# A change to a kernel

A Trainium2 kernel in raw Bass. Each change is traced through the code before it is run; then its result is given, and at the end why.

## The inputs

From the reference program:

~~~python
D_MODEL = 1024
BATCH = 1
SEQ = 512
DEPTH = 2
ATT_HEADS = 8
ATT_KV_GROUPS = 2
ATT_HPG = ATT_HEADS // ATT_KV_GROUPS
HEAD_DIM = 64
D_ATT = ATT_HEADS * HEAD_DIM
D_KV = ATT_KV_GROUPS * HEAD_DIM
N_BRANCH = 3
CMP_LEN = 32
CMP_STRIDE = 16
CMP_HIDDEN = 256
SLC_BLOCK = 64
SLC_TOPN = 16
WINDOW = 512
Q_BLOCK = 128
SEL_FORCE = 1.0e4
REL_BUCKETS = 32
REL_MAX_DIST = 128
GMLP_GROUPS = 4
GMLP_GROUP_DIM = 64
D_GMLP = GMLP_GROUPS * GMLP_GROUP_DIM
GMLP_CHUNK = 128
SSM_HEADS = 4
SSM_HEAD_DIM = 64
D_SSM = SSM_HEADS * SSM_HEAD_DIM
SSM_GROUPS = 2
SSM_STATE = 128
SSM_CONV = 4
SSM_CHUNK = 256
D_XBC = D_SSM + 2 * SSM_GROUPS * SSM_STATE
D_MIX = D_ATT + D_GMLP + D_SSM
D_ATT_IN = D_ATT + 6 * D_KV + ATT_HEADS * N_BRANCH
D_GMLP_IN = 2 * D_GMLP
D_SSM_IN = D_SSM + D_XBC + SSM_HEADS
D_IN = D_ATT_IN + D_GMLP_IN + D_SSM_IN
D_FF = 2816
N_SUB = 3
ALPHA = (2 * DEPTH) ** 0.25
BETA = (8 * DEPTH) ** -0.25
LN_EPS = 1e-5
_first_inputs = first_inputs
D_MIX_2 = D_MODEL
def setup_inputs(seed=0):
    out = dict(first_inputs(seed))
    for name, value in second_inputs(seed + 1).items():
        if name != "x":
            out[name + "_2"] = value
    return out
def setup_inputs(seed=0):
    import zlib
    import numpy as np
    out = dict(_drawn_inputs(seed))
    spreads = {}
    factors = {'dn_norm_g_2': 5.558, 'sc_norm_g_2': 3.063, 'norm2_g_2': 2.956, 'final_norm_g_2': 2.863}
    for name, (base, spread) in spreads.items():
        noise = np.random.default_rng([zlib.crc32(name.encode()), seed]).standard_normal(out[name].shape)
        drawn = base * np.exp(spread * noise) if base else spread * noise
        out[name] = __import__('jax').numpy.asarray(drawn.astype(out[name].dtype))
    for name, factor in factors.items():
        out[name] = (out[name] * factor).astype(out[name].dtype)
    return out
~~~

## The kernel

This version passes the check below. Parts that the changes do not touch are left out, as marked.

~~~python
import math
from collections import namedtuple
from contextlib import ExitStack, contextmanager
import numpy as np
import concourse.bass as bass
from concourse import mybir
F32 = mybir.dt.float32
F32R = mybir.dt.float32r
ALU = mybir.AluOpType
ACT = mybir.ActivationFunctionType
AX = mybir.AxisListType
P = 128
# ... lines 13 to 15 left out
DT = D // P
F = 2816
FT = F // P
# ... lines 19 to 36 left out
D_SSM, SH, SG, NSTATE, SCONV = 256, 4, 2, 128, 4
XBC_OFF = Z_OFF + D_SSM
D_XBC = D_SSM + 2 * SG * NSTATE
# ... lines 40 to 46 left out
SCW, SCCONV = 512, 3
# ... lines 48 to 76 left out
class Ahead:
    def __init__(self, nc, tag, load, slots=2, first=None, count=0):
        self.landed = [nc.alloc_semaphore(f"{tag}_ahead{s}") for s in range(slots)]
        self.load = lambda sp, *slots: load(sp, self.landed, *slots)
        self.first, self.count = first, count
    def first_high_act(self, act, M):
        act.wait_ge(self.landed[0], self.count)
# ... lines 84 to 86 left out
    def half_pe(self, pe, M, half, S=None):
# ... lines 88 to 108 left out
    return nc.inline_tensor(np.ascontiguousarray(value, np.float32), name=name).ap()
# ... lines 110 to 119 left out
def low_part(dve, low, value, high):
    return dve.tensor_tensor(low, value, high.bitcast(F32), ALU.subtract)
def keep_running(pe, M, bank, n):
    for _ in range(n):
        pe.matmul(M.ps[:, bank, 0:2 * P], M.ident[:], M.tri[:, 0:2 * P], start=True, stop=True)
# ... lines 125 to 132 left out
def setup(nc, M, I, ahead, hid):
# ... lines 134 to 137 left out
    with stage(nc, "setup", "consts tri_landed onehot x_landed rel_landed mask_row turned copied tape_ready tape_copied "
# ... lines 139 to 145 left out
        ada, part = sb("ada_chunks", 4, DT, T), sb("ada_part", 3, T)
# ... lines 147 to 171 left out
        def _(pool):
            for n, c in enumerate(order):
                for k in (0, 4):
                    pool.dma_start(ada[:, n, k:k + 4], I.ada_w[0].rearrange("(k p) n -> p k n", p=P)[:, k:k + 4, T * c:T * (c + 1)]
                                   ).then_inc(ada_landed[2 * n + k // 4], 16)
        @block.tensor
        def _(pe):
# ... lines 179 to 209 left out
            def ada_products(n):
                pe.wait_ge(ada_landed[2 * n + 1], 16)
                for k in range(on_dve(n), DT):
                    pe.matmul(row_bank(n), M.ccol[:, k:k + 1].to_broadcast([P, P]), ada[:, n, k, :], start=(k == on_dve(n)), stop=False)
# ... lines 214 to 245 left out
            for k in range(HALF, DT):
                if k > HALF:
                    keep_running(pe, M, 2, 1)
# ... lines 249 to 251 left out
        def _(act):
            act.wait_ge(S.c_landed, 16)
            act.activation(M.ccol[:], M.ccol[:], ACT.Silu).then_inc(S.c_ready, 1)
# ... lines 255 to 277 left out
        def _(dve):
# ... lines 279 to 281 left out
            def ada_chunk(n):
# ... lines 283 to 285 left out
                dve.tensor_scalar(part[:, n % 3, :], ada[:, n, 0, :], M.ccol[:, 0:1], None, ALU.mult).then_inc(S.ada_mac, 1)
                for k in range(1, on_dve(n)):
# ... lines 288 to 290 left out
                    dve.scalar_tensor_tensor(out=part[:, n % 3, :], in0=ada[:, n, k, :], scalar=M.ccol[:, k:k + 1],
# ... lines 292 to 306 left out
            def low(d):
                dve.wait_ge(S.h_high, d + 1)
                low_part(dve, M.h_low[:, d, :], h[:, d % 4, :], M.h_high[:, d, :]).then_inc(S.h_ready, 1)
# ... lines 310 to 322 left out
            for d in range(4):
                low(d)
# ... lines 325 to 329 left out
            for d in range(4, DT):
                value(d)
                if d > 4:
                    low(d - 1)
            low(DT - 1)
# ... lines 335 to 339 left out
        self.M, self.I, self.pieces = M, I, len(columns) * (DT // ADA_K)
# ... lines 341 to 379 left out
        M = self.M
# ... lines 381 to 433 left out
class Down:
    SLOTS = 4
    def __init__(self, nc, memory, tag, M, I, boundary, w_down, raw, rows_high, rows_low, following, gate=None, gate_there=False, extra=0, vec=None):
        sb = tensors(nc, memory, tag + "_")
        self.following, self.gate_there, self.extra = following, gate_there, extra
        self.nc, self.M, self.I, self.boundary = nc, M, I, boundary
        self.rows = w_down.rearrange("(f p) n -> f p n", p=P)
        self.n = self.rows.shape[0]
        self.raw, self.high, self.low = raw, rows_high, rows_low
# ... lines 443 to 445 left out
        count = {"ln": 2, "ln_rms": 3, "rms": 1, "final": 1}[boundary.kind]
        self.vec = [sb(f"vec{n}", D) for n in range(count)] if vec is None else [vec(n) for n in range(count)]
# ... lines 448 to 457 left out
        M, I, b = self.M, self.I, self.boundary
# ... lines 459 to 487 left out
    def low_dve(self, dve, S, f):
        return low_part(dve, self.low[f % self.SLOTS], self.raw[f % self.raws], self.high[f % self.SLOTS])
    def products(self, pe, i, f, act_parts, columns=range(2)):
        tokens = slice(i * P, (i + 1) * P)
        high, low = act_parts
        s = f % self.SLOTS
        for c in columns:
            cols = slice(c * T, (c + 1) * T)
            mm = product(pe, self.M.ps[:, 2 * i + c, :], (high[:, tokens], low[:, tokens]),
                         (self.high[s][:, cols], self.low[s][:, cols]), f == 0, f == self.n - 1)
        return mm
    def last_pe(self, pe, S, parts):
        first = self.n - self.SLOTS
        twice = self.boundary.kind == "ln_rms"
        for i in range(TT - 1):
            for f in range(first, self.n):
                if i == 0:
                    pe.wait_ge(S.rows_split, f + 1)
                mm = self.products(pe, i, f, parts(f))
                if f == first and i >= 2 and not twice:
                    self.turn_pe(pe, S, i - 2)
            mm.then_inc(S.y_ready, 1)
        for c in range(2):
            for f in range(first, self.n):
                mm = self.products(pe, TT - 1, f, parts(f), (c,))
            mm.then_inc(S.y_ready, 1)
            if c == 0:
# ... lines 515 to 520 stand in the diff
        if self.filled and i == TT - 2:
            pe.wait_ge(S.square_ready, 2 * (i + 1))
            keep_running(pe, self.M, 2 * i, self.filled[i])
        if self.filled and i == TT - 1:
            pe.wait_ge(S.h_low, 1)
            keep_running(pe, self.M, 0, self.filled[i])
        if i == TT - 1:
            pe.wait_ge(S.next_low, 1)
            pe.wait_ge(S.h_low, 2)
            self.following.half_pe(pe, self.M, 0)
        pe.wait_ge(S.h_ready, i + 1)
        for d in range(DT):
            if i == TT - 1 and d == HALF:
# ... lines 534 to 538 left out
    def square_act(self, act, S, i, column, bias=None):
        M = self.M
# ... lines 541 to 546 left out
        M = self.M
# ... lines 548 to 554 left out
        M, kind = self.M, self.boundary.kind
# ... lines 556 to 576 left out
        M = self.M
# ... lines 578 to 591 left out
        M = self.M
# ... lines 593 to 599 left out
        M = self.M
# ... lines 601 to 622 left out
        M = self.M
# ... lines 624 to 639 left out
        M, kind = self.M, self.boundary.kind
# ... lines 641 to 683 left out
        M = self.M
# ... lines 685 to 723 left out
        self.M, self.I, self.layer, self.sub = M, I, layer, sub
# ... lines 725 to 729 left out
        x, M = self.M.xr[:, i, :], self.M
# ... lines 731 to 744 left out
def ffn_ahead(nc, M, tag, w_gate, w_up):
    return Ahead(nc, tag, lambda sp, landed, *slots: [ffn_load(sp, M, landed, w_gate, w_up, s, s) for s in slots or range(2)], first=ffn_first, count=32)
def ffn(nc, M, I, tag, w_gate, w_up, w_down, boundary, mine, ahead=None, ada=None, residual=None, hid=None, carried=True):
    signals = ("wide_high wide_split projected silu_done hidden_done "
               "first_high first_split rows0_landed rows1_landed rows2_landed")
    signals += DOWN_SIGNALS + CARRY_SIGNALS + (ADA_SIGNALS if ada else "") + (RESIDUAL_SIGNALS if residual else "")
    with ExitStack() as memory, stage(nc, tag, signals, mine) as (block, S):
        sb, sr = tensors(nc, memory, tag + "_"), rounded(nc, memory, tag + "_")
        kept = hid is not None
        hid = hid if kept else sb("hid", FT, T)
# ... lines 755 to 764 left out
        if ada:
            ada.slots = rows[:, 0:2].rearrange("p s (k n) -> p s k n", k=ADA_K)
            ada.part, ada.sums = sb("ada_part", ADA_PARTS, T), sb("ada_sums", 72)
# ... lines 768 to 770 left out
        def _(sp):
            if res:
                res.load(sp, S)
            for f in range(2, FT):
# ... lines 775 to 779 left out
            if ada:
                ada.store(sp, S)
# ... lines 782 to 784 left out
            if ahead is not None:
                sp.wait_ge(S.wide_split, FT - 1)
                ahead.load(sp)
            for f in range(3, FT):
                down.load_rows(sp, S, f)
                if f == SPENT_ROW:
                    sp.wait_ge(S.rows_split, SPENT)
                    down.load_vectors(sp, S)
            if boundary.kind == "final":
                down.store_sp(sp, S)
        if ada:
            @block.gpsimd
            def _(pool):
                for n in range(ada.pieces):
# ... lines 799 to 805 stand in the diff
        def _(pe):
            for f in range(FT):
                s = f % 2
                high, low = view(w_high, s), view(w_low, s)
                bank = lambda which: M.ps[:, 2 * s + which, :]
                if ada and 1 <= f - 2 <= ada_last:
                    for c in ada_chunks(f - 2):
                        ada.columns_pe(pe, S, c)
                if f >= 2:
                    pe.wait_ge(S.hidden_done, f - 1)
                if f == 0:
                    if carried:
                        mine.half_pe(pe, M, 1, S)
                    else:
                        keep_running(pe, M, 2, 2)
                    for k in range(DT):
                        if k % HALF == 0:
                            pe.wait_ge(S.first_split, 1 + k // HALF)
                        mm = product(pe, bank(1), (high[:, 1, k], low[:, 1, k]), (M.h_high[:, k, :], M.h_low[:, k, :]), k == 0, k == DT - 1)
                else:
                    pe.wait_ge(S.wide_split, f)
                    for which in range(2):
                        for k in range(DT):
                            mm = product(pe, bank(which), (high[:, which, k], low[:, which, k]),
                                         (M.h_high[:, k, :], M.h_low[:, k, :]), k == 0, k == DT - 1)
                mm.then_inc(S.projected, 1)
                if ada and f == ada_last + 3:
                    ada.turn_pe(pe, S)
            pe.wait_ge(S.rows_split, 1)
            for i in (2, 3, 0, 1):
                if i == 0:
                    pe.wait_ge(S.hidden_done, FT)
                mm = down.products(pe, i, 0, (hid_high[:, 0], hid_low[:, 0]))
            mm.then_inc(S.down_done, 1)
            for f in range(1, FT - down.SLOTS):
# ... lines 841 to 846 left out
        def _(act):
# ... lines 848 to 852 left out
            def silu(f):
# ... lines 854 to 856 left out
                act.activation(sil[:, f % 2, :], M.ps[:, 2 * (f % 2), :], ACT.Silu).then_inc(S.silu_done, 1)
            def split_rows(f):
                if f == 0:
                    act.wait_ge(S.projected, FT - 1)
                if f == 2:
                    act.wait_ge(S.projected, FT)
# ... lines 863 to 870 left out
            for f in range(2, FT):
                silu(f - 2)
                split(f)
            silu(FT - 2)
            split_rows(0)
            split_rows(1)
            silu(FT - 1)
            act.wait_ge(S.hidden_done, FT)
            for f in range(2, FT):
# ... lines 880 to 882 left out
        def _(dve):
# ... lines 884 to 891 left out
            def low_rows(f):
                if f == 0:
                    dve.wait_ge(S.projected, FT - 1)
# ... lines 895 to 897 left out
            def ada_pieces(f):
                if ada and 1 <= f <= ada_last:
                    for n in range(ada_at[f - 1], ada_at[f]):
                        ada.sum(dve, S, n)
            if carried:
                carry_low(dve, S, M)
            for n, ks in enumerate(first_pieces):
                dve.wait_ge(S.first_high, n + 1)
                low_part(dve, view(w_low, 0)[:, 1, ks], view(M.raw, 0)[:, 1, ks], view(w_high, 0)[:, 1, ks]).then_inc(S.first_split, 1)
            split(1)
            for f in range(2, FT):
                hidden(f - 2)
                split(f)
                ada_pieces(f - 1)
                if ada and 1 <= f - 3 <= ada_last:
                    for c in ada_chunks(f - 3):
                        ada.columns_dve(dve, S, c)
                if res and 2 <= f < 2 + TT:
# ... lines 916 to 922 stand in the diff
            down.scale_dve(dve, S, 1)
            low_rows(0)
            down.scale_dve(dve, S, 2)
            low_rows(1)
            hidden(FT - 1)
            down.scale_dve(dve, S, 3)
            for f in range(2, FT):
                low_rows(f)
                if f + 2 < FT:
                    down.scale_dve(dve, S, f + 2)
            down.norm_dve(dve, S)
SPLIT_SIGNALS = " w0_landed w1_landed w_high w_split"
# ... lines 935 to 938 left out
def chunks_ahead(nc, M, tag, pieces):
    first = lambda M: M.raw[:, 0].rearrange("p (k n) -> p k n", k=DT)[:, :, 0:P]
    return Ahead(nc, tag, lambda sp, landed: [load_chunk(sp, M, landed, pieces, c) for c in range(2)], first=first, count=16 * len(pieces[0]))
class Chunks:
    WIDTH = 256
    FIRST = [slice(0, HALF), slice(HALF, DT)]
    def __init__(self, nc, memory, tag, M, pieces, landed):
        self.M, self.pieces, self.landed = M, pieces, landed
        self.raw = M.raw[:].rearrange("p s (k n) -> p s k n", k=DT)
        self.high, self.low = (rounded(nc, memory, tag + "_")(name, 2, DT, self.WIDTH) for name in ("w_high", "w_low"))
# ... lines 949 to 965 left out
    def first_low(self, dve, S):
        carry_low(dve, S, self.M)
        for n, ks in enumerate(self.FIRST):
            dve.wait_ge(S.first_high, n + 1)
            low_part(dve, self.low[:, 0, ks, P:2 * P], self.raw[:, 0, ks, P:2 * P], self.high[:, 0, ks, P:2 * P]).then_inc(S.first_split, 1)
# ... lines 971 to 974 left out
    def round_low(self, dve, S, c):
        dve.wait_ge(S.w_high, c)
        cols = slice(0, self.width[c])
        low_part(dve, self.low[:, c % 2, :, cols], self.raw[:, c % 2, :, cols], self.high[:, c % 2, :, cols]).then_inc(S.w_split, 1)
    def parts(self, c, k, cols):
        return self.high[:, c % 2, k, cols], self.low[:, c % 2, k, cols]
def project(nc, M, I, tag, chunks, tiles, others=(), mine=None, ahead=None, dve_steps=None, act_steps=None, residual=None, pe_steps=None,
            banks=8, more="", last_others=(), late_others=(), taps=(), residual_from=1):
    last_tile = [max(n for n, t in enumerate(tiles) if t[0] == c) for c in range(len(chunks))]
    engine_of = [t[3] for t in tiles]
    def evacuated(n):
        return engine_of[:n + 1].count(engine_of[n])
    signals = "product act_evacuated dve_evacuated taps_landed others_landed late_landed step_chain conv_done first_high first_split" + SPLIT_SIGNALS + CARRY_SIGNALS
    signals += (RESIDUAL_SIGNALS if residual else "") + more
    with ExitStack() as memory, stage(nc, tag, signals, mine) as (block, S):
        W = Chunks(nc, memory, tag, M, chunks, mine.landed)
        done = {"act": S.act_evacuated, "dve": S.dve_evacuated}
# ... lines 992 to 1017 left out
        def _(pe):
            for n, (c, cols, i, _, _) in enumerate(tiles):
# ... lines 1020 to 1023 left out
                if n >= banks:
                    pe.wait_ge(done[engine_of[n - banks]], evacuated(n - banks))
# ... lines 1026 to 1039 left out
        def _(act):
            W.first_high(act, S)
            W.round_high(act, S, 1)
            for n, (c, _, i, engine, evacuate) in enumerate(tiles):
                if engine == "act":
                    act.wait_ge(S.product, n + 1)
                    evacuate(act, M.ps[:, n % banks, :], i).then_inc(S.act_evacuated, 1)
# ... lines 1047 to 1112 left out
def mixer1_project(nc, M, A, I, l, mine, ahead, residual):
# ... lines 1114 to 1129 left out
    def turn_gates(pe, S):
        pe.wait_ge(S.act_evacuated, n_gate + 1)
# ... lines 1132 to 1140 left out
    def turn_values(b):
        def step(pe, S):
            pe.wait_ge(S.act_evacuated, by_act(n_values[b]))
# ... lines 1144 to 1182 left out
def mixer1_attend(nc, M, A, I, l, mine, ahead):
    chunks, tiles = mixer1_part(I.w_in[l], LATE), mixer1_tiles(A, LATE)
    pairs = [(i, a) for i in range(TT) for a in range(HPG)]
    N = len(pairs)
# ... lines 1187 to 1191 left out
    engine_of = [t[3] for t in tiles]
    def evacuated(n):
        return engine_of[:n + 1].count(engine_of[n])
    signals = ("scores biased shifted probs turned first_copied second_copied pv weights weights_turned weights_copied summed mixed norm_chain product act_evacuated dve_evacuated "
               "cleared conv_chain convolved dt_chain dt_size dt_exp dt_plus dt_ln first_high first_split "
               "placed half_used v_gelu v_chain var_ready root_ready sums_col ws_turned" + SPLIT_SIGNALS)
    with ExitStack() as memory, stage(nc, f"attn_{l}", signals, mine) as (block, S):
# ... lines 1199 to 1205 left out
        done = {"act": S.act_evacuated, "dve": S.dve_evacuated}
# ... lines 1207 to 1210 left out
        acc = A.silz[:].rearrange("p i n -> p (i n)").rearrange("p (r t) -> p r t", t=T)
# ... lines 1212 to 1228 left out
        def _(pe):
# ... lines 1230 to 1261 left out
            def turn_weights(p):
                pe.wait_ge(S.weights, p + 1)
                for b in range(2):
                    mm = pe.transpose(M.ps[:, 4 + p % 2, P * (2 + b):P * (3 + b)],
                                      weights[:, p % 2, b, :], M.ident[:])
                mm.then_inc(S.weights_turned, 1)
            def dense(half):
                for n, begin, end in (plan[half] if half < 2 * N else []):
# ... lines 1270 to 1272 left out
                    if begin == 0 and n >= 2:
                        pe.wait_ge(done[engine_of[n - 2]], evacuated(n - 2))
# ... lines 1275 to 1286 left out
            def first_compression(pairs):
                if 0 in pairs:
                    last = max(n for n in range(len(tiles)) if n % 2 == 0)
                    pe.wait_ge(done[engine_of[last]], evacuated(last))
# ... lines 1291 to 1297 left out
            def sums_col():
                pe.wait_ge(S.biased, 2 * N)
# ... lines 1300 to 1311 left out
            for p in range(N + 1):
                if p < N:
                    scores(2 * p)
                if p >= 1:
                    turn(2 * p - 2)
                dense(2 * p)
                if p < N:
                    scores(2 * p + 1)
                if p == N:
                    first_compression(range(PAIRS // 4, PAIRS // 2))
                if p >= 1:
                    values(2 * p - 2)
                    turn(2 * p - 1)
                dense(2 * p + 1)
# ... lines 1326 to 1335 stand in the diff
                if engine_of[n] == engine:
                    e.wait_ge(S.product, n + 1)
                    if n == first_silz:
                        e.wait_ge(S.convolved, XT)
                    tiles[n][4](e, M.ps[:, 6 + n % 2, :], tiles[n][2]).then_inc(done[engine], 1)
        def next_pieces(half):
            due = []
            for c in range(2, len(chunks)):
                begin = half_of[last_tile[c - 2]] + 1
                end = max(begin, start_of[first_tile[c]] - 1)
                due += [(c, q) for q in range(PIECES) if min(begin + q, end) == half]
            return due
        def piece(c, q):
            ks, cols = slice(q * DT // PIECES, (q + 1) * DT // PIECES), slice(0, W.width[c])
            return tuple(w[:, c % 2, ks, cols] for w in (W.high, W.low, W.raw))
        @block.scalar
        def _(act):
# ... lines 1353 to 1359 left out
            def copy(m):
                act.wait_ge(S.turned, 2 * m + 1)
                if m >= 2:
                    act.wait_ge(S.pv, m - 1)
                act.copy(turned[:, m % 2, 0, 0:keys(m)], M.ps[:, 2, 0:keys(m)]).then_inc(S.first_copied, 1)
            def copy_weights(p):
                act.wait_ge(S.weights_turned, p + 1)
                act.copy(weights[:, p % 2].rearrange("p b n -> p (b n)"), M.ps[:, 4 + p % 2, 2 * P:]).then_inc(S.weights_copied, 1)
            def dense(half):
                evacuate("act", act, half)
                for c, q in next_pieces(half):
                    high, _, raw = piece(c, q)
                    act.wait_ge(S.product, last_tile[c - 2] + 1)
                    act.wait_ge(W.landed[c % 2], W.landings[c])
                    act.copy(high, raw).then_inc(S.w_high, 1)
            act.wait_ge(W.landed[0], W.landings[0])
            for k in range(DT):
# ... lines 1377 to 1386 stand in the diff
                        W.round_high(act, S, 1)
                    if p == 1 and b == 0:
                        act.activation(A.a_neg[:], A.a_log[:], ACT.Exp)
                        act.wait_ge(S.dt_size, 1)
                        act.activation(A.dt_e[:], A.dt_e[:], ACT.Exp, scale=-1.0).then_inc(S.dt_exp, 1)
                    if p == 2 and b == 0:
                        act.wait_ge(S.dt_plus, 1)
                        act.activation(A.dt_ln[:], A.dt_u[:], ACT.Ln).then_inc(S.dt_ln, 1)
                    dense(2 * p + b)
                    if p == N - 2 and b == 1:
                        act.wait_ge(S.act_evacuated, evacuated(last_uv))
                        act.activation(A.uv[:, :, D_GMLP:], A.uv[:, :, D_GMLP:], ACT.Gelu_apprx_tanh).then_inc(S.v_gelu, 1)
                        act.activation(A.uv[:, :, 0:D_GMLP], A.uv[:, :, 0:D_GMLP], ACT.Gelu_apprx_tanh)
                    if p == N - 1 and b == 1:
# ... lines 1401 to 1412 stand in the diff
                i, a = tile_of(m)
                start = (TT - 1 - i) * P
                if m == 0:
                    dve.wait_ge(mine.landed[2], 16)
                dve.wait_ge(S.scores, m + 1)
                if m >= 3:
                    dve.wait_ge(S.turned, 2 * (m - 3) + 2)
                for g in range(GROUPS):
                    ins = dve.tensor_tensor_reduce(probs(m, g), M.ps[:, g, 0:keys(m)], A.bias_all[:, a + HPG * g, start:start + keys(m)],
                                                   1.0, FLOOR, ALU.add, ALU.max, top[:, m % 4, g:g + 1])
                ins.then_inc(S.biased, 1)
                dve.wait_ge(S.biased, m + 1)
                dve.tensor_scalar(shift[:, m % 4, :], top[:, m % 4, :], FLOOR, -1.0, ALU.max, ALU.mult).then_inc(S.shifted, 1)
            def copy(m):
                dve.wait_ge(S.turned, 2 * m + 2)
                if m >= 2:
                    dve.wait_ge(S.pv, m - 1)
                dve.tensor_copy(turned[:, m % 2, 1, 0:keys(m)], M.ps[:, 3, 0:keys(m)]).then_inc(S.second_copied, 1)
# ... lines 1431 to 1452 left out
            def dense(half):
                evacuate("dve", dve, half)
                for c, q in next_pieces(half):
                    high, low, raw = piece(c, q)
                    dve.wait_ge(S.w_high, split_count(c) - PIECES + q + 1)
                    low_part(dve, low, raw, high).then_inc(S.w_split, 1)
# ... lines 1459 to 1488 left out
            def center(i):
                v = A.uv[:, i, D_GMLP:]
                v_link(dve.scalar_tensor_tensor(out=v, in0=v, scalar=A.mv[:, i, 0:1], in1=A.ln_g[:], op0=ALU.subtract, op1=ALU.mult))
                dve.scalar_tensor_tensor(out=v, in0=v, scalar=A.rstd[:, i:i + 1], in1=A.ln_b[:], op0=ALU.mult, op1=ALU.add)
# ... lines 1493 to 1510 left out
            for k in range(DT):
                dve.wait_ge(S.first_high, k + 1)
                low_part(dve, W.low[:, 0, k], W.raw[:, 0, k], W.high[:, 0, k]).then_inc(S.first_split, 1)
            for p in range(N + 2):
                for b in range(2):
                    if p == N - 1 and b == 0:
                        statistics()
                    if p == N and b == 0:
                        reciprocals()
                        center(0)
                        center(1)
                    if p < N:
                        biased(2 * p + b)
                    if 1 <= p <= N:
                        copy(2 * p - 2 + b)
                    if 1 <= p <= N and b == 0:
                        weigh(p - 1)
                    if p == N - 1 and b == 0:
                        aggregates()
                    if p == N and b == 0:
                        center(2)
# ... lines 1532 to 1536 left out
                                                 op1=ALU.max).then_inc(S.dt_size, 1)
                    if p == 1 and b == 1:
                        dve.wait_ge(S.dt_exp, 1)
                        dve.tensor_scalar(A.dt_u[:], A.dt_e[:], 1.0, None, ALU.add).then_inc(S.dt_plus, 1)
                        dve.wait_ge(S.dt_plus, 1)
                        dt_link(dve.scalar_tensor_tensor(out=A.dt_r[:], in0=A.dt_u[:], scalar=-1.0, in1=A.dt_e[:], op0=ALU.add,
                                                         op1=ALU.subtract))
                        dt_link(dve.tensor_scalar(A.dt[:], A.dt[:], 0.0, None, ALU.max))
                        dt_link(dve.tensor_tensor(A.dt[:], A.dt[:], A.dt_r[:], ALU.subtract))
                    if p == 2 and b == 1:
                        dve.wait_ge(S.dt_ln, 1)
                        dt_link(dve.tensor_tensor(A.dt[:], A.dt[:], A.dt_ln[:], ALU.add))
                        dve.scalar_tensor_tensor(out=A.a[:], in0=A.dt[:], scalar=-1.0,
# ... lines 1550 to 1560 stand in the diff
    for j in range(2):
        slot = M.raw[:, j].rearrange("p (m n) -> p m n", m=half)
        mm = pe.matmul(M.ps[both * j:both * (j + 1), 6, 0:CMP_HID], A.blk[:, j, half * h + q].rearrange("p g n -> p (g n)"),
                       slot[:, q, :], start=(h == 0 and q == 0), stop=(h == 1 and q == half - 1), skip_group_check=True)
    return mm
def mixer1_rest(nc, M, A, I, l, mine, ahead):
    hpg = SH // SG
    starts = [P * (TT * k - k * (k - 1) // 2) for k in range(TT)]
    pitch = CMP_LEN
    both = GROUPS * pitch
    half = PAIRS // 2
    with ExitStack() as memory, stage(
            nc, f"rest_{l}", "spatial gated local_turned local_high local_low half_used "
# ... lines 1574 to 1577 left out
        square, xdt, decay = sb("square", SG, T), sb("xdt", TT, D_SSM), sb("decay", SH, starts[-1] + P)
        cs, ncs, root = A.cs, A.ncs, sb("root", SG * TT)
# ... lines 1580 to 1586 left out
        silz = A.silz[:].rearrange("p i n -> p (i n)").rearrange("p (g t) -> p g t", g=SG)
# ... lines 1588 to 1600 left out
        def _(pe):
# ... lines 1602 to 1613 left out
            def states(g, k):
# ... lines 1615 to 1619 left out
                pe.matmul(M.ps[:, 0, 0:T - k * P], xbc[:, 2 + g, k * P:(k + 1) * P], xbc[:, 2 + SG + g, k * P:],
# ... lines 1621 to 1697 left out
            def square_sums():
                pe.wait_ge(S.squared, SG)
                for g in range(SG):
# ... lines 1701 to 1703 left out
            def turn_roots():
                pe.wait_ge(S.recip_ready, 1)
                for g in range(SG):
# ... lines 1707 to 1718 left out
            keep_running(pe, M, 7, 2)
# ... lines 1720 to 1725 left out
            keep_running(pe, M, 2, 1)
            scores(1)
            rows(3)
            keep_running(pe, M, 2, 2)
# ... lines 1730 to 1732 left out
            keep_running(pe, M, 2, 1)
# ... lines 1734 to 1744 left out
            keep_running(pe, M, 5, 1)
            values(2)
            keep_running(pe, M, 5, 1)
# ... lines 1748 to 1751 left out
            keep_running(pe, M, 2, 2)
        @block.scalar
        def _(act):
# ... lines 1755 to 1769 left out
            def copy(i):
                act.wait_ge(S.turned, i + 1)
                if i:
                    act.wait_ge(S.values, i)
                act.copy(turned_c[0:N_CMP, 0:HPG * P], M.ps[0:N_CMP, 6, :]).then_inc(S.first_copied, 1)
# ... lines 1775 to 1813 left out
            for g in range(SG):
# ... lines 1815 to 1818 left out
        def _(dve):
# ... lines 1820 to 1849 left out
            def copy(i):
                dve.wait_ge(S.turned, i + 1)
                if i:
                    dve.wait_ge(S.values, i)
                dve.tensor_copy(turned_c[0:N_CMP, HPG * P:], M.ps[0:N_CMP, 7, :]).then_inc(S.second_copied, 1)
# ... lines 1855 to 1857 left out
            def add_skip(g):
# ... lines 1859 to 1862 left out
                dve.tensor_tensor(xbc[:, g, :], xbc[:, g, :], silz[:, g, :], ALU.mult).then_inc(S.y_gated, 1)
# ... lines 1864 to 1897 left out
            def variance():
                dve.wait_ge(S.sums_ready, 1)
                dve.tensor_scalar(root[:], M.ps[:, 0, 0:SG * TT], SG / D_SSM, LN_EPS, ALU.mult, ALU.add).then_inc(S.var_ready, 1)
# ... lines 1901 to 1969 left out
def mix_out(nc, M, I, tag, w_out, boundary, mine, ahead, gate=None, first=False):
    with ExitStack() as memory, stage(nc, tag, "first_scaled first_high first_split" + DOWN_SIGNALS, mine) as (block, S):
# ... lines 1972 to 1989 left out
        def _(pe):
# ... lines 1991 to 1995 left out
            for c in range(2):
                pe.wait_ge((S.first_split, S.rows_split)[c], 1)
                for i in range(TT):
                    tokens = slice(i * P, (i + 1) * P)
                    mm = product(pe, half(M.ps[:, 2 * i:2 * i + 2, :].rearrange("p c n -> p (c n)"), c),
                                 (parts(0)[0][:, tokens], parts(0)[1][:, tokens]), (half(down.high[0], c), half(down.low[0], c)),
# ... lines 2002 to 2021 left out
        def _(dve):
# ... lines 2023 to 2030 left out
            for c in range(2):
                dve.wait_ge((S.first_high, S.rows_high)[c], 1)
                low_part(dve, half(down.low[0], c), half(down.raw[0], c), half(down.high[0], c)).then_inc((S.first_split, S.rows_split)[c], 1)
# ... lines 2034 to 2042 left out
def mixer1(nc, M, I, l, mine, ahead):
    with ExitStack() as outer:
        A = Memory()
        A.layer = l
        sb = tensors(nc, outer, f"a{l}_")
        A.mix, A.mix_local = sb("mix", TT, HEADS * HD), sb("mix_local", TT, D_GMLP + D_SSM)
        A.gate = A.mix_local[:].rearrange("p i n -> p (i n)")[:, 0:D]
        rows_ahead = out_ahead(nc, M, f"out1_{l}", I.w_out[l], True)
        with ExitStack() as memory:
# ... lines 2052 to 2058 left out
            A.silz, A.dt, A.a = sb("silz", TT, D_SSM), sb("dt", TT, SH), sb("a", TT, SH)
            A.dt_e, A.dt_u, A.dt_r, A.dt_ln = (sb(f"dt_{x}", TT, SH) for x in "eurl")
            A.d_skip, A.norm_g = sb("d_skip", SG), sb("norm_g", SG)
# ... lines 2062 to 2064 left out
            A.zT = A.silz[:].rearrange("p i n -> p (i n)").rearrange("p (c t) -> p c t", t=T)
# ... lines 2066 to 2089 left out
def mixer2_project(nc, M, A, I, l, mine, ahead):
    cols = lambda a, n: slice(a, a + n)
    def copy(engine, dst):
        return lambda e, ps, i: (e.copy if engine == "act" else e.tensor_copy)(dst, ps)
    def silu(half):
        return lambda act, ps, i: act.activation(A.silz[:, i, 256 * half:256 * (half + 1)], ps[:, 0:256], ACT.Silu)
# ... lines 2096 to 2101 left out
    others = [(A.sc_w[:, j, :], I.sc_conv_w_2[l, j].rearrange("(c p) -> p c", p=P)) for j in range(SCCONV)]
# ... lines 2103 to 2130 left out
    def conv_silu(u):
        def step(act, S):
            act.wait_ge(S.conv_done, u + 1)
            act.activation(A.qkv[:, u, :], A.qkv[:, u, :], ACT.Silu).then_inc(S.silu_done, 1)
# ... lines 2135 to 2192 left out
    def gain(n):
        def step(dve, S, link):
# ... lines 2195 to 2197 left out
            z = A.silz[:, i, 256 * half:256 * (half + 1)].rearrange("p (h d) -> p h d", d=DHD)
# ... lines 2199 to 2228 left out
def mixer2_delta(nc, M, A, I, l, mine, ahead):
# ... lines 2230 to 2234 left out
    with ExitStack() as memory, stage(nc, f"delta_{l}", "sums chain gains gain_exp g_rows diff decay rows_exp q_scaled kk qk "
               "lt_ready qk_ready k_turned v_turned nat_ready masked t1 t1_copied x_up xy_ready y_turned x_copied u_ready w_ready u_copied w_copied "
               "ws state_read v_new o o_squared o_copied o_normed s_add s_ready root_ready prep_free mix_turned mix_high mix_ready sc_high "
               "w_high w_split product act_evacuated dve_evacuated gated squared sc_sqrt sc_root sc_turned sc_scaled pad gate_chain row_high", mine) as (block, S):
# ... lines 2239 to 2261 left out
        done = lambda e: S.sc_scaled if e >= GATED else S.act_evacuated if by_act(e) else S.dve_evacuated
        evacuated = lambda e: e - GATED + 1 if e >= GATED else sum(f < GATED and by_act(f) == by_act(e) for f in sequence[:place[e] + 1])
        gated_dst = lambda e: (A.scT[:, e // 3, :], A.gate_c[:, (e // 3) % 2, :], A.prod[:, (e // 3) % 2, SCCONV - 1:])[e % 3]
# ... lines 2265 to 2272 left out
        def _(pe):
# ... lines 2274 to 2371 left out
            for u in range(UNITS + 1):
# ... lines 2373 to 2384 left out
                if UNITS - 3 <= u < UNITS - 1:
                    keep_running(pe, M, 7, 2)
# ... lines 2387 to 2437 left out
            keep_running(pe, M, 0, 3)
            turn_output(TT - 1)
            keep_running(pe, M, 0, 2)
        @block.scalar
        def _(act):
# ... lines 2443 to 2447 left out
            def evacuate(n):
                e = sequence[n]
                if e >= GATED or by_act(e):
# ... lines 2451 to 2455 left out
                    else:
                        if e // 3 >= 2 and e % 3:
                            act.wait_ge(S.gated, e // 3 - 1)
                        act.copy(gated_dst(e), tile_bank(n)).then_inc(S.act_evacuated, 1)
# ... lines 2460 to 2475 left out
            def copy(u):
                n, i = u // TT, u % TT
                act.wait_ge(S.t1, u + 1)
                if n > 1:
                    act.wait_ge(S.x_up, u - 2 * TT + 1)
                if n < LAST:
                    act.copy(T1[:, i], M.ps[:, first_bank(u)]).then_inc(S.t1_copied, 1)
                else:
                    act.copy(crossed(T1[:, i], 1, 0), crossed(M.ps[:, first_bank(u)], 1, 0)).then_inc(S.t1_copied, 1)
# ... lines 2485 to 2532 left out
        def _(dve):
            link, gate_link = chain(dve, S.chain), chain(dve, S.gate_chain)
            def low(e):
                dve.wait_ge(S.w_high, e + 1)
                low_part(dve, w_low[:, e % 2], raw(e), w_high[:, e % 2]).then_inc(S.w_split, 1)
            def gated_convolution(n, part):
# ... lines 2539 to 2542 left out
                x, y = A.prod[:, c % 2, :], A.gate_c[:, c % 2, :]
                if part == 0:
                    for tile in range(3 * c, 3 * c + 3):
                        dve.wait_ge(done(tile), evacuated(tile))
                    gate_link(dve.tensor_tensor(x[:, SCCONV - 1:], x[:, SCCONV - 1:], y, ALU.mult))
                    gate_link(dve.tensor_scalar(y, x[:, 0:T], A.sc_w[:, 0, c:c + 1], None, ALU.mult))
                    return
                j = part
                gate_link(dve.scalar_tensor_tensor(out=y, in0=x[:, j:j + T], scalar=A.sc_w[:, j, c:c + 1], in1=y,
                                                   op0=ALU.mult, op1=ALU.add))
                if part == SCCONV - 1:
                    dve.tensor_tensor(A.scT[:, c, :], y, A.scT[:, c, :], ALU.mult).then_inc(S.gated, 1)
            def evacuate(n):
# ... lines 2556 to 2561 left out
                if e + 2 < GATED:
                    low(e + 2)
# ... lines 2564 to 2569 left out
                dve.scalar_tensor_tensor(out=A.scT[:, c, :], in0=A.scT[:, c, :], scalar=A.sc_g[:, c:c + 1], in1=tile_bank(n),
                                         op0=ALU.mult, op1=ALU.mult).then_inc(S.sc_scaled, 1)
            eye = M.ident[:].unsqueeze(1).to_broadcast([P, DH, P])
            def mask(u):
                n, i = u // TT, u % TT
                if n:
                    dve.wait_ge(S.t1, u - TT + 1)
                else:
                    dve.wait_ge(S.lt_ready, i + 1)
                    dve.wait_ge(S.qk_ready, i + 1)
                dve.tensor_tensor(heads(A.BT[:, i]), heads(A.LT[:, i]), M.levels[:, n, :].unsqueeze(1).to_broadcast([P, DH, P]),
                                  ALU.mult).then_inc(S.masked, 1)
                if n == 0:
# ... lines 2583 to 2595 stand in the diff
                D, LT = A.D[:, i], A.LT[:, i]
                dve.wait_ge(S.rows_exp, i + 1)
                link(dve.tensor_tensor(heads(D), heads(M.ps[:, 0]), cols(A.G, i), ALU.subtract))
                dve.scalar_tensor_tensor(out=heads(D), in0=heads(D), scalar=0.0, in1=M.mask_neg[:].unsqueeze(1).to_broadcast(
                    [P, DH, P]), op0=ALU.min, op1=ALU.add).then_inc(S.diff, 1)
                if i:
                    evacuate(i - 1)
                dve.wait_ge(S.decay, i + 1)
                dve.wait_ge(S.kk, i + 1)
                link(dve.tensor_tensor(LT, M.ps[:, 2], D, ALU.mult))
                dve.tensor_tensor(LT, LT, M.ps[:, 1], ALU.mult).then_inc(S.lt_ready, 1)
                dve.wait_ge(S.qk, i + 1)
                dve.tensor_tensor(A.qk[:, i], M.ps[:, 3], D, ALU.mult).then_inc(S.qk_ready, 1)
# ... lines 2609 to 2663 left out
            def gate_output(i):
                dve.wait_ge(S.o_squared, i + 1)
                dve.tensor_tensor(A.mix[:, i, :], M.ps[:, 1 + i % 2], A.silz[:, i, :], ALU.mult).then_inc(S.o_copied, 1)
# ... lines 2667 to 2700 left out
def mixer2(nc, M, I, l, mine, ahead):
    with ExitStack() as outer:
        A = Memory()
        A.layer = l
        sb = tensors(nc, outer, f"b{l}_")
        A.mix, A.scT = sb("mix", TT, DW), sb("scT", SCT, T)
        rows_ahead = out_ahead(nc, M, f"out2_{l}", I.w_out_2[l], False)
        with ExitStack() as memory:
            sb = tensors(nc, memory, f"b{l}_")
            A.qkv, A.silz = sb("qkv", 3 * DH, T), sb("silz", TT, DW)
            A.g, A.beta, A.norm_g = sb("g", TT, DH), sb("beta", TT, DH), sb("norm_g", DHD)
            A.sc_w, A.sc_g, A.eps = sb("sc_w", SCCONV, SCT), sb("sc_g", SCT), sb("eps", 2)
# ... lines 2713 to 2721 left out
            with ExitStack() as inner:
# ... lines 2723 to 2727 left out
                A.prod, A.gate_c, A.sq, A.sc_root = sb("prod", 2, T + SCCONV - 1), sb("gate_c", 2, T), sb("sc_sq", T), sb("sc_root", TT)
# ... lines 2729 to 2732 left out
def program(nc, I, out):
    HELD.clear()
    with ExitStack() as memory:
        sb, sr = tensors(nc, memory, "m_"), rounded(nc, memory, "m_")
        M = Memory()
        M.xr = sb("xr", TT, D)
        M.h_high, M.h_low = sr("h_high", DT, T), sr("h_low", DT, T)
        M.ident, M.tri, M.ones = sb("ident", P), sb("tri", T + 3 * P), sb("ones", P)
        M.raw = sb("raw", 2, 2 * D)
        M.first_high, M.first_low = sr("first_high", 2 * P), sr("first_low", 2 * P)
        M.stat, M.nmean, M.rstd = sb("stat", 16), sb("nmean", TT), sb("rstd", 2 * TT)
        M.ps = memory.enter_context(nc.psum_tensor("m_ps", [P, 8, T], F32))
        wide = lambda tag, l, n: ffn_ahead(nc, M, f"{tag}_{l}", I.ffn_w1[l, n], I.ffn_w3[l, n])
        wide2 = lambda l: ffn_ahead(nc, M, f"ffn3_{l}", I.ffn_w_gate_2[l], I.ffn_w_up_2[l])
        with ExitStack() as inner:
# ... lines 2748 to 2756 left out
            hid = tensors(nc, first_memory, "m_")("hid", FT, T)
            M.open_early(nc, "first")
            setup(nc, M, I, first_ahead, hid)
            for l in range(DEPTH):
# ... lines 2761 to 2764 left out
                ffn(nc, M, I, f"ffn0_{l}", I.ffn_w1[l, 0], I.ffn_w3[l, 0], I.ffn_w2[l, 0], Boundary("ln", l, 0),
                    first_ahead, project_ahead, ada=Ada(M, I, columns, finished), residual=None if first else (l - 1, 2),
# ... lines 2767 to 2771 left out
                if first:
                    after = first_ahead = wide("ffn0", 1, 0)
                    boundary = Boundary("ln", l, 2)
                    ada = Ada(M, I, [(0, 16), (0, 17)] + [(1, c) for c in range(6)],
                              [("gate", 0, 2), ("shift", 1, 0), ("gate", 1, 0)])
                else:
                    after = chunks_ahead(nc, M, "proj2_0", mixer2_chunks(I.w_in_2[0]))
                    boundary = Boundary("ln_rms", l, 2, I.norm1_g_2[0])
                    ada = Ada(M, I, [(1, 16), (1, 17)], [("gate", 1, 2)])
                ffn(nc, M, I, f"ffn2_{l}", I.ffn_w1[l, 1], I.ffn_w3[l, 1], I.ffn_w2[l, 1], boundary, ffn_second, after,
                    ada=ada, residual=(l, 1))
        sb = tensors(nc, memory, "m_")
        M.levels, M.mask_neg = sb("levels", LEVELS, P), sb("mask_neg", P)
# ... lines 2785 to 2812 left out
~~~

## The check

Each version is built for the chip and then run in the instruction-level simulator with its race detector on. The run must end, and the outputs must be finite and agree with the reference within bounds. A version can fail by a data race, a semaphore race, a deadlock, NaN or inf, wrong values, a read of memory that it has not written, or a refusal by the build. The simulator fills memory that was never written with NaN and refuses most reads of bytes that still belong to an earlier tile. The race detector takes semaphore waits and drains, with what follows from them, as order. Queue order serves between TensorE's matmuls and transposes, except in the row-tile case below; on another engine it does not order a compute instruction's write after an earlier compute instruction's read, whatever the distance. It also counts as data races, when nothing orders them, two engines on one PSUM bank and 32-partition quadrant, reads included; two matmuls from different row tiles of one tiling mode into one bank and quadrant; and two Pool instructions in which different Q7 cores both read or both write the same 16 partitions, the cores being counted from each operand's start partition. A wait on an engine's compute instruction covers its earlier compute instructions. Most reads of SBUF or PSUM bytes last written under another tensor's name are refused, padding included.

## Change 1, to the kernel above

~~~diff
--- before.py
+++ after.py
@@ -515,6 +515,8 @@
                 self.turn_pe(pe, S, 0 if twice else TT - 3)
         for i in range(1 if twice else TT - 2, TT):
             self.turn_pe(pe, S, i)
+        if twice:
+            keep_running(pe, self.M, 2, 3)
     def turn_pe(self, pe, S, i):
         if self.boundary.kind == "final":
             return
@@ -799,7 +801,7 @@
                     if n >= 2:
                         pool.wait_ge(S.ada_mac, ADA_K * (n - 1))
                     ada.load(pool, S, n)
-        ada_last = FT - 6
+        ada_last = FT - 5
         ada_at = [f * ada.pieces // ada_last for f in range(ada_last + 1)] if ada else None
         ada_chunks = lambda f: [c for c in range(len(ada.columns)) if ada_at[f - 1] < 4 * (c + 1) <= ada_at[f]]
         @block.tensor
@@ -916,7 +918,7 @@
                     res.tile_dve(dve, S, f - 2)
                 if ada and f == ada_last + 3:
                     ada.finish_dve(dve, S)
-                if ada and f == ada_last + 5:
+                if ada and f == ada_last + 4:
                     ada.copy_dve(dve, S)
             down.scale_dve(dve, S, 0)
             hidden(FT - 2)
@@ -1326,10 +1328,12 @@
                 if p == N - 1:
                     first_compression(range(PAIRS // 4))
                 if p == N:
+                    turn_weights(N - 1)
                     sums_col()
                     turn_ws()
                 if p >= 1:
                     values(2 * p - 1)
+                if 1 <= p < N:
                     turn_weights(p - 1)
         def evacuate(engine, e, half):
             for n in (ended(half - 1) if 1 <= half <= 2 * N else []):
@@ -1377,10 +1381,10 @@
                 act.copy(W.high[:, 0, k], W.raw[:, 0, k]).then_inc(S.first_high, 1)
             for p in range(N + 1):
                 for b in range(2):
+                    if p >= 1:
+                        copy(2 * p - 2 + b)
                     if p < N:
                         exps(2 * p + b)
-                    if p >= 1:
-                        copy(2 * p - 2 + b)
                     if p >= 2 and b == 0:
                         copy_weights(p - 2)
                     if p == 0 and b == 0:
@@ -1401,12 +1405,14 @@
                         act.wait_ge(S.var_ready, 1)
                         act.activation(A.rstd[:], A.rstd[:], ACT.Sqrt).then_inc(S.root_ready, 1)
                         act.wait_ge(S.convolved, XT)
+                    if p == N and b == 0:
+                        act.wait_ge(S.act_evacuated, engine_of.count("act"))
+                        act.activation(A.silz[:], A.silz[:], ACT.Silu)
                     if p == N:
                         for c in ((0, 1), (2, 2 + SG, 3, 3 + SG))[b]:
                             act.activation(xbc[:, c, :], xbc[:, c, :], ACT.Silu, bias=A.conv_b[:, c:c + 1])
-            copy_weights(N - 1)
-            act.wait_ge(S.act_evacuated, engine_of.count("act"))
-            act.activation(A.silz[:], A.silz[:], ACT.Silu)
+                            if c == 2 + SG:
+                                copy_weights(N - 1)
         @block.vector
         def _(dve):
             def biased(m):
@@ -1550,11 +1556,12 @@
                                                  in1=A.a_neg[:].unsqueeze(1).to_broadcast([P, TT, SH]), op0=ALU.mult, op1=ALU.mult)
                     steps(2 * p + b)
                     dense(2 * p + b)
+                if p == N:
+                    center(3)
                 if p >= 2:
                     combine(p - 2)
                 if p == N:
                     sums_copy()
-                    center(3)
                     ws_mask()
 def compression_products(pe, M, A, h, q):
     both, half = GROUPS * CMP_LEN, PAIRS // 2
@@ -2583,13 +2590,13 @@
                     dve.wait_ge(S.masked, u + 1)
                     link(dve.tensor_tensor(heads(Y[:, i]), eye, heads(A.BT[:, i]), ALU.subtract))
             low(0)
-            gate_link(dve.memset(A.prod[:, :, 0:SCCONV - 1], 0.0))
-            low(1)
             dve.wait_ge(S.sums, 1)
             link(dve.tensor_copy(A.G[:], M.ps[:, 7, 0:16]))
             link(dve.tensor_copy(A.gain[:, 0:16], M.ps[:, 7, 0:16]))
             link(dve.tensor_tensor(A.gain[:, 16:32], M.ps[:, 7, 16:32], A.G[:], ALU.subtract))
             dve.tensor_copy(A.gain[:, 32:48], M.ps[:, 7, 16:32]).then_inc(S.gains, 1)
+            gate_link(dve.memset(A.prod[:, :, 0:SCCONV - 1], 0.0))
+            low(1)
             dve.wait_ge(S.gain_exp, 1)
             link(dve.tensor_tensor(A.bg[:], A.gain[:, 0:16], beta_all, ALU.mult))
             for i in range(TT):
~~~

### Trace

1. Hunks in order.
 - (a) `last_pe` gains `keep_running(pe, self.M, 2, 3)` when `twice`: PE writes to bank 2, columns 0:256.
 - (b) `ada_last` goes from 16 to 17 (FT = 2816/128 = 22), and `copy_dve` stays at trip 21 (17+4, was 16+5).
 - (c) PE in `mixer1_attend`: `turn_weights(N - 1)` moves ahead of `sums_col`, `turn_ws` and `values(2N-1)`. It touches PSUM bank 4 + p%2, columns 256:512, and `weights`, `weights_turned`.
 - (d) ACT: `copy(2p-2+b)` comes before `exps(2p+b)`.
 - (e) ACT: the Silu on `A.silz` moves to p = N, b = 0; `copy_weights(N-1)` moves to p = N, b = 1, after channel 2+SG.
 - (f) DVE: `center(3)` moves before `combine(N-2)`.
 - (g) `mixer2_delta` DVE: the `A.prod` memset and `low(1)` move after the gains.

2. Hunk (a). Does anything still read bank 2? The transposes' destination is left out. The code does `keep_running(pe, self.M, 2 * i, ...)` at i = 2 just before turning tile 2, so tile i appears to own banks 2i and 2i+1, and tile 1 owns bank 2. The i = 3 turn runs `pe.wait_ge(S.h_low, 2)` first, which fits two tiles already read. The new matmuls follow that wait on PE. `M.ident` and `M.tri` belong to the outer memory. No printed reader conflicts, though the exact meaning of `h_low` is unseen.

3. Hunk (b), run by hand. DVE: `ada_pieces(f-1)` reaches 17 at trip 18, `columns_dve` reaches chunk step 17 at trip 20, `finish_dve` is at trip 20, `copy_dve` at 21, the last trip of `range(2, FT)`. PE: `columns_pe` reaches step 17 at trip 19 and `turn_pe` follows the products of trip 20. `finish_dve` does not need that turn, and `copy_dve` at trip 21 comes after it. PE's trip 20 needs `hidden_done` 19 and `wide_split` 20, both given by DVE trip 20 before `finish_dve`. No cycle shows. Can the down products overwrite an ada bank too early? `pe.wait_ge(S.rows_split, 1)` is fed by `low_rows(0)`, issued on DVE after trip 21, as before. The bodies of `Ada` are left out.

4. Hunk (d). Does `copy(2p-2)` on ACT now wait for something that needs `exps(2p)`? It waits `turned` 2m+1, from PE `turn(2p-2)`, which needs the earlier exps; before it on PE stands `scores(2p)`, whose output DVE's `biased` reads. At b = 1, `turn(2p-1)` follows `values(2p-2)` and `dense(2p)`. The first needs `copy(2p-2)`, and ACT's `dense(2p)` precedes b = 1. For p = 1, p = 8 and p = 16 the order is the same, so no printed wait closes a loop.

5. Hunk (c) in numbers. TT = 4 and HPG = 4, so N = 16 on the printed lines. At p = 16 PE now issues `turn(30)`, the compression, `values(30)`, `turn(31)`, `turn_weights(15)`, `sums_col`, `turn_ws`, `values(31)`. `turn_weights(15)` writes `M.ps[:, 4 + p % 2, P * (2 + b):...]`, that is bank 5, columns 256:512. It waits `S.weights` 16, which `weigh(15)` should give on DVE at p = 16, b = 0. Deadlock is not seen: `weigh` precedes DVE's `sums_copy`.

6. Where does `values(31)` write? Its lines are left out, so the banks are counted. Scores use banks 0 and 1 (`M.ps[:, g, 0:keys(m)]`), the turned probabilities 2 and 3, dense tiles 6 and 7 (`6 + n % 2`). Up to 512 keys fill the banks of scores and turned. What remains is banks 4 and 5, columns 0:256, exactly two 128-wide blocks beside the weights' blocks `P * (2 + b)`. Is the bank chosen by m or by pair? Chosen by m%2, m = 31 gives bank 5. Chosen by pair p%2, pair 15 gives bank 5 as well. Either way it is the bank of `turn_weights(15)`.

7. Who reads bank 5 meanwhile? ACT `copy_weights(15)` executes `act.copy(..., M.ps[:, 4 + p % 2, 2 * P:])`, on all 128 partitions. Its only printed wait is `act.wait_ge(S.weights_turned, p + 1)`, 16. Before the change that increment came after `values(31)` on PE, and a wait on an engine's compute instruction covers its earlier compute instructions, so the copy was ordered behind the pv write. Now the increment comes before `values(31)`.

8. Does another wait order the two? ACT's preceding `copy(31)` waits `S.pv` for m - 1 = 30, which is met by values 0 through 29, not by 31. The Silus between wait on nothing from PE. In the other direction, `values(31)` needs `first_copied` 32 from ACT `copy(31)` at p = 16, b = 1, and `second_copied` from DVE. ACT issues `copy_weights(15)` only after `copy(31)` and two Silu activations (channels 2 and 4), so that signal does not cover the read. Position on ACT delays the read without ordering it. An unseen wait on `weights_copied` 16 inside `values(31)` would close this; no printed line suggests one, since the earlier order had no need of it.

9. Do disjoint columns excuse it? The Trainium skill's page "PSUM — Partial Sum Buffer" says a TensorE write and a ScalarE read in one bank × quadrant collide whatever columns they touch; ordering must be by bank. The check counts it as a data race. For p < N the change keeps `values(2p-1)` before `turn_weights(p-1)`: p = 1 gives bank 4, p = 8 gives bank 5, both in the old order. Only the last trip is exposed.

10. Hunk (e), Silu. Is `silz` complete at p = 16, b = 0? The evacuation of half 2N is in `dense(2p+b)` with half 32, printed earlier in that trip, and `act.wait_ge(S.act_evacuated, engine_of.count("act"))` stands before the activation. `acc` shares these bytes; the first silz evacuation waits `S.convolved` XT. Closed by those waits.

11. Hunk (f): `center(3)` uses `A.mv` and `A.rstd` as `center(2)` does in the same p = 16 trip, and `v_link` orders the two writes. Delaying `combine(14)` a little holds no printed wait that `center(3)` needs.

12. Hunk (g): `low(1)` waits `S.w_high` 2, now after the gains. The gains wait `S.sums` 1; the PE lines before `sums` are left out, but delaying `low(1)` could matter only if `sums` came after a product of tile 1. The memset keeps `gate_link` and still precedes the first `gated_convolution`, which is reached through later steps.

13. Weighing: the fault in steps 6 to 9 rests on a bank deduced rather than printed, but the free space allows only 4 or 5 and both parities give 5. The earlier stages (ffn with ada) run first and appear sound. The forecast is a PSUM bank conflict in the attend stage: PE `values(2N-1)` writing bank 5 against ACT `copy_weights(N-1)` reading it, with nothing ordering the two.

Verdict before the run: it fails with a data race (chance of passing: 14 in 100).

### Result

The version failed with a data race.

~~~text
PsumBankConflict: PSUM bank conflict (core 0): PE WRITE(m_ps) and the earlier Activation READ(m_ps) both use PSUM bank 5, partitions 0-31, and nothing orders them: the earlier instruction is Activation instruction #322 and engine PE is only synchronized with Activation instructions through #319.
Prior Instruction I-5198 : ACT TensorCopy wait:S[attn_0_weights_turned]>=16 out=[dt.float32@attn_0_weights_set+256:[[512, 128], [1, 256]]] in=[dt.float32@m_ps_set+2816:[[4096, 128], [1, 256]]]  update:S[attn_0_weights_copied]++1
Current Instruction I-4846 :  PE Matmult wait:S[attn_0_second_copied]>=32 out=[dt.float32@m_ps_set+2688:[[4096, 64], [1, 128]]] in=[dt.float32@attn_0_turned_set+1024:[[2048, 128], [1, 128]], dt.float32@a0_vw_set:[[512, 128], [1, 64]]] start_tensor_calc=True stop_tensor_calc=False tile_size=(128, 64) tile_position=(0, 0) 
~~~

## Trying a fix

Steps 6 to 8 found this. PE I-4846, waiting `second_copied` 32, is `values(31)` at offset 2688, bank 5 column 128; ACT I-5198 is `copy_weights(15)` at 2816, column 256. Waiting for `pv` 32 before that copy restores their order and keeps the early transpose.

~~~diff
--- before.py
+++ after.py
@@ -1413,4 +1413,5 @@
                             act.activation(xbc[:, c, :], xbc[:, c, :], ACT.Silu, bias=A.conv_b[:, c:c + 1])
                             if c == 2 + SG:
+                                act.wait_ge(S.pv, 2 * N)
                                 copy_weights(N - 1)
         @block.vector
~~~

The printed waits on `pv` count one per `values`, so 32 covers `values(31)`. Its `first_copied` 32 comes from ACT `copy(31)`, issued before the new wait, and `second_copied` 32 from DVE `copy(31)`, so no loop shows. The old order of write and read in bank 5 returns. The risk left is a fault that this stop hid: the moved Silu on `silz`, `ln_rms` in `last_pe`, or the moved lines in `mixer2_delta`. Chance of passing: 83 in 100.

The patched version passed the check.

The run confirms that `pv` reaches 32 and that the wait orders the pair, in the simulator and not on a chip. The forecast's one `pv` count per `values` rests on a left-out increment. The patch cures the fault and keeps every hunk. It gives up the overlap of the last copy with `values(31)`, and holds the Silus of channels 3 and 5 behind it. PE could instead wait for `weights_copied` 16 before `values(31)`; that form was not run. No hunk was tested alone.

## Why change 1 failed

The rule comes from the check: two engines using one PSUM bank and quadrant need an order, whatever the columns. Before the change, the count on `weights_turned` came after the last `values` on PE, so waiting for it covered that write too.

A chip can be harmed: the Trainium skill's "PSUM — Partial Sum Buffer" measured TensorE-write against ScalarE-read collisions there, disjoint columns included, with error 1004 and wrong reads, when the accesses overlap.

The trace in hindsight. Steps 5 to 9 decided it. Step 6 deduced the bank because the lines of `values` are left out; the message gives bank 5 and settles that. It also settles step 8's doubt: no unseen wait on `weights_copied` orders the write.

Step 4 is false in "For p = 1, p = 8 and p = 16 the order is the same": at p = 16 PE runs no `scores(32)`, since `scores` is guarded by `if p < N`; the finding is untouched.

Steps 2, 3 and 12 rested on left-out lines. The recounts hold: `ada_last` 17, `copy_dve` at trip 21, `copy(31)` waiting for `pv` 30. The patched version keeps those hunks and passed.

To carry over. When a PE write that signals another engine is moved ahead of another PE write to the same PSUM bank, check that the reader of the signal is still ordered against the write left behind, by bank and quadrant and not by columns.
